# A change to a kernel

A Trainium2 kernel in raw Bass. Each change is traced through the code before it is run; then its result is given, and at the end why.

## The inputs

From the reference program:

~~~python
D_MODEL = 2048
BATCH = 1
SEQ = 256
DEPTH = 2
W_CONV = D_MODEL // 2
HEAD_DIM = 64
N_Q_HEADS = (D_MODEL // 2) // HEAD_DIM
N_KV_HEADS = N_Q_HEADS // 4
GQA_GROUP = N_Q_HEADS // N_KV_HEADS
W_ATT = N_Q_HEADS * HEAD_DIM
W_KV = N_KV_HEADS * HEAD_DIM
W_MIX = W_CONV + W_ATT
IN_SPLITS = [W_CONV, W_CONV, W_CONV, W_ATT, W_KV, W_KV, W_ATT]
W_IN = sum(IN_SPLITS)
CONV_WIDTH = 31
CONV_PAD = CONV_WIDTH // 2
WINDOW = 128
BLK = 128
NUM_BUCKETS = 32
MAX_DISTANCE = 128
PLE_DIM = 256
EPS = 1e-6
NEG = -1e30
DEPTH_2 = 1
D_MIX = D_MODEL
RWKV_HEAD = 64
RWKV_WIDTH = D_MIX // 2
RWKV_HEADS = RWKV_WIDTH // RWKV_HEAD
DECAY_LORA = 64
AAA_LORA = 64
GATE_LORA = 160
GN_EPS = 64e-5
QK_NOPE = 128
QK_ROPE = 64
V_HEAD = 128
MLA_WIDTH = D_MIX - RWKV_WIDTH
MLA_HEADS = MLA_WIDTH // V_HEAD
Q_LORA = 512
KV_LORA = 512
ROPE_THETA = 10000.0
Q_BLOCK = 128
D_FF = 5632
CONV_W = 3
NORM_EPS = 1e-6
NEG_INF = -1e30
D_IN = sum(IN_SPLITS_2)
_drawn_inputs = setup_inputs
def setup_inputs(seed=0):
    out = dict(first_inputs(seed))
    for name, value in second_inputs(seed + 1).items():
        if name != "x":
            out[name + "_2"] = value
    return out
def setup_inputs(seed=0):
    import zlib
    import numpy as np
    out = dict(_drawn_inputs(seed))
    spreads = {}
    factors = {'norm_g': 4.811,
     'conv_b': 3.686,
     'cln_g': 6.134,
     'cln_b': 7.198,
     'sink': 8.0,
     'pe_g': 3.612,
     'rwkv_w2_2': 32.399,
     'rwkv_k_k_2': 15.575,
     'rwkv_gn_w_2': 11.149,
     'rwkv_gn_b_2': 31.183,
     'mla_q_norm_g_2': 8.0,
     'mla_kv_norm_g_2': 5.586,
     'ffn_conv_b_2': 19.193,
     'rwkv_k_a_2': 3.38,
     'ffn_norm_g_2': 5.172}
    for name, (base, spread) in spreads.items():
        noise = np.random.default_rng([zlib.crc32(name.encode()), seed]).standard_normal(out[name].shape)
        drawn = base * np.exp(spread * noise) if base else spread * noise
        out[name] = jnp.asarray(drawn.astype(out[name].dtype))
    for name, factor in factors.items():
        out[name] = (out[name] * factor).astype(out[name].dtype)
    return out
~~~

## The kernel

This version passes the check below. Parts that the changes do not touch are left out, as marked.

~~~python
import numpy as np
from contextlib import ExitStack
import concourse.bass as bass
from concourse import mybir
F32 = mybir.dt.float32
F32R = mybir.dt.float32r
I32 = mybir.dt.int32
ALU = mybir.AluOpType
ACT = mybir.ActivationFunctionType
AX = mybir.AxisListType
P = 128
D = 2048
T = 256
KB = D // P
DEPTH = 2
HEADS, KV_HEADS, DH = 16, 4, 64
# ... lines 17 to 25 left out
MLA_H, NOPE, ROPE, VH = 8, 128, 64, 128
FF_KB = 5632 // P
FF_CHUNKS = (32, 12)
RW_B = 8
CH = 32
# ... lines 31 to 33 left out
IN2_UNITS = 35
# ... lines 35 to 47 left out
    at = 0
# ... lines 49 to 105 left out
def program(nc, xT, pT, weights, params, sinks, rel_bias, lora, positions, consts, onehot, band_mask, masks, inv_freq, table, chunk_mats, out):
    ctx = ExitStack()
    with ctx:
        word = 0
        def place(name, shape, dtype=F32, at=None):
            nonlocal word
            n = int(np.prod(shape[1:]))
            n = (n + 7) // 8 * 8
            if at is None:
                at, word = word, word + n
            assert 4 * (at + n) <= room, (name, at + n, room // 4)
            return nc.alloc_sbuf_tensor_at(name, list(shape), dtype, offset=base + 4 * at)
# ... lines 118 to 141 left out
        area = word
        opnd = [place("opA", [P, KB, 2 * T], F32R), place("opB", [P, KB, 2 * T], F32R)]
        arena = word
        arena_n = room // 4 - arena
        ps = ctx.enter_context(nc.psum_tensor("ps", [P, 8, 512], F32))
# ... lines 147 to 162 left out
        def spread(x, n, at=1):
            dims = [list(d) for d in x.ap]
# ... lines 165 to 200 left out
        def act_cross(act, u0, j, i, b, read, bank=None):
# ... lines 202 to 379 left out
        att_probsT = [place(f"probsT{x}", [P, 8, P], at=area + x * KB * 2 * T) for x in range(2)]
        att_keysT = [place(f"keysT{x}", [P, KV_HEADS, T], at=area + x * KB * 2 * T + 8 * P) for x in range(2)]
        fr_counts = {"p_in": 16, "p_hi": 1, "p_lo": 1, "gate": 24, "gated": 24, "y_first": 1, "sum_first": 1, "y_sum": 1,
                     "tok": 1, "v_read": 1, "k_read": 1,
                     "sink": 8, "scores": 8, "biased": 8, "top": 8, "neg": 8, "exps": 8, "probsT": 8, "probsT_read": 8,
                     "out": 8, "normed": 8, "mixed": 8, "hi": 8, "lo": 8,
                     "mean": 1, "centred": 1, "y_sq": 2, "var_mm": 2, "var": 1, "dev": 1, "inv": 1, "scaled": 1,
# ... lines 387 to 389 left out
        ml, wi, ch, no = {}, {}, {}, {}
        gs = {n: sig("gate_" + n) for n in ("g_hi", "g_lo", "g_rows", "w_hi", "stack", "stack_end")}
        def reuse_front_semaphores():
            over = iter(fr_sigs.values())
            for signals, names in ((ml, ("scores", "biased", "exps", "normed", "probsT", "probsT_read", "outT", "stored", "inverse")),
                                   (wi, ("tok", "tok_read", "sc", "masked", "G", "G_read", "aq", "aq_read", "ry", "ry_read", "mn", "mn_read", "ends", "held")),
# ... lines 396 to 400 left out
        def phase_front(l, u0, op, nxt, ready=None, summed=None):
# ... lines 402 to 422 left out
            def _(sp):
                def bias(h):
                    if h >= 2:
                        sp.wait_ge(*fr["biased"](h - 1))
                    row = table[2 * h:2 * h + 2, 0, :]
                    hankel = bass.AP(tensor=row.tensor, offset=row.offset + 1, ap=[[1, P], [512 * P, 2], [1, BAND]])
# ... lines 429 to 449 left out
            def _(act):
# ... lines 451 to 461 left out
                def exps(h):
                    s = st[:, h % 3, :]
                    act.wait_ge(*fr["top"](h + 1))
                    act.activation(s[:, 4:8], s[:, 0:4], ACT.Copy, scale=-1.0).then_inc(fr["neg"].sem, 1)
                    act.wait_ge(*fr["neg"](h + 1))
                    for x in range(4):
                        ins = act.activation(sm[:, x, :], sm[:, x, :], ACT.Exp, bias=s[:, 4 + x:5 + x], accum_out=s[:, 12 + x:13 + x])
                    ins.then_inc(fr["exps"].sem, 1)
                    if h + 1 < PAIRS:
                        act.wait_ge(*fr["exps"](h + 1))
                        put_sink(h + 1)
                def probs(h):
# ... lines 474 to 476 left out
                    act.activation(probsT[:, :, :], ps[:, 2:4, :], ACT.Copy).then_inc(fr["probsT_read"].sem, 1)
# ... lines 478 to 482 left out
                def affine(f):
                    y = ps[:, fin_bank[f % 2], 0:T]
                    if f == 0:
                        act.wait_ge(*fr["scaled"](1))
# ... lines 487 to 499 left out
                for m in range(46):
# ... lines 501 to 511 left out
                    if m == 7:
                        act.wait_ge(ev_done.sem, u0 + SLOTS.index(("k", 1)) + 3)
                        for x in range(2):
                            for e in range(2):
                                ins = act.activation(keysT[DH * e:DH * e + DH, x:x + 3:2, :], k_s[DH * x:DH * x + DH, :, :], ACT.Copy)
# ... lines 517 to 524 left out
                    if x == 2 and 0 <= h < PAIRS:
                        exps(h)
# ... lines 527 to 563 left out
            def _(v):
# ... lines 565 to 623 left out
                def biased(h):
# ... lines 625 to 630 left out
                    for e in range(2):
                        rows = bias_t[:, h % 2, e, 0:T]
                        dims = [list(d) for d in rows.ap]
                        both = bass.AP(tensor=rows.tensor, offset=rows.offset + T - 1, ap=[dims[0], [P, 2], [-1, T]])
                        ins = v.scalar_tensor_tensor(sm[:, 2 * e:2 * e + 2, 0:T], ps[:, 2 + e, :].rearrange("p (q t) -> p q t", q=2), DH ** -0.5, both,
                                                     ALU.mult, ALU.add)
                    ins.then_inc(fr["biased"].sem, 1)
                    v.wait_ge(*fr["biased"](h + 1))
                    v.tensor_reduce(s[:, 0:4], sm[:, :, :], axis=AX.X, op=ALU.max).then_inc(fr["top"].sem, 1)
                def normed(h):
                    s = st[:, h % 3, :]
                    v.wait_ge(*fr["exps"](h + 1))
# ... lines 643 to 669 left out
                for m in range(44):
# ... lines 671 to 674 left out
                    if x == 0 and 0 <= h < PAIRS:
                        biased(h)
# ... lines 677 to 697 left out
                    if m == 40:
# ... lines 699 to 701 left out
                        v.tensor_tensor(y_ln[:, :, :], y_ln[:, :, :], spread(ps[:, 5, 0:T], CB), ALU.mult).then_inc(fr["scaled"].sem, 1)
# ... lines 703 to 733 left out
            def _(pe):
                def scores(h):
# ... lines 736 to 739 left out
                    for qb in range(2):
                        for e in range(2):
                            r = slice(DH * e, DH * e + DH)
# ... lines 743 to 751 left out
                def values(h):
                    pe.wait_ge(*fr["probsT_read"](h + 1))
                    if h:
                        pe.wait_ge(*fr["mixed"](h))
                    for kb in range(2):
                        for e in range(2):
                            mm = pe.matmul(ps[DH * e:DH * e + DH, 4, T:2 * T], v_tok[:, kb, DH * (h // 2):DH * (h // 2) + DH],
# ... lines 759 to 826 left out
        e_raw = place("e_raw", [P, KB, T], at=arena)
        e_sqd, e_sumd = sig("e_sqd"), sig("e_sumd")
        e_sq = place("e_sq", [P, KB, T], at=arena + KB * T)
        sq2 = place("sq2", [P, 2, T], at=arena + 39 * T)
        ssq2 = place("ssq2", [P, 2, T], at=arena + 41 * T)
        in2_gain = place("in2_gain", [P, KB], at=arena + 43 * T + 64)
# ... lines 833 to 850 left out
        def phase_residual(u0, op, nxt, gain=None, gated=False, per_block=1, kb=KB, e_gain=None, e_front=None, squares=0, ready=None, flip=0, wide=False, order=None, early=None):
# ... lines 852 to 863 left out
            head = 4 if ready is not None else 0
# ... lines 865 to 872 left out
            def _(act):
# ... lines 874 to 910 left out
                else:
                    units(act, u0, n_units - 4 * last4, body, head=4 if squares else 0)
# ... lines 913 to 918 left out
            def _(v):
# ... lines 920 to 953 left out
                steps = (1 if nxt is not None or gain is not None else 0) + (1 if gated or wide else 0)
                if e_gain is not None:
                    units(v, u0, 8, body, link, steps * 4)
                    stat_dve(v, stat)
                    units(v, u0 + 8, 8, lambda j, i, m: body(j + 8, i, m + 8), link, steps * 4)
                else:
                    units(v, u0, n_units - 4 * last4, body, link, steps * 4 // per_block, head=4 if early is not None else 0)
# ... lines 961 to 988 left out
            def _(pe):
# ... lines 990 to 998 left out
                if e_gain is not None:
# ... lines 1000 to 1002 left out
                    units(pe, u0, 8, body, head=4)
                    body(8, 0, 8, (8, root_sum))
                    units(pe, u0 + 9, 7, lambda j, i, m: body(j + 9, i, m + 9))
                else:
                    units(pe, u0, n_units - 4 * last4, body, head=head)
                    if last4:
                        for m in range(n_units - 4, n_units):
                            body(m, 0, m)
            return stage
        second = area + 2 * KB * T
        uS = place("uS", [P, IN2_UNITS, T], at=arena)
        r_, k_, v_ = uS[:, 0:8, :], uS[:, 8:16, :], uS[:, 16:24, :]
        wa, g0, g1 = uS[:, 24, :], uS[:, 25, :], uS[:, 26, :]
        kpe = uS[64:128, 26, :]
        latent = uS[:, SHIFTED:IN2_UNITS, :]
        slot_block = [24, 25, 26] + [x + n for n in range(RW_B) for x in (8, 0, 16)] + list(range(SHIFTED, IN2_UNITS))
        a_gate = place("a_gate", [P, RW_B, T], at=area)
        kk = place("kk", [P, RW_B, T], at=area + 8 * T)
        bonus = place("bonus", [P, RW_B, T], at=area + 16 * T)
        inst = place("inst", [P, CH * CH], at=area + 24 * T)
        sol = place("sol", [P, CH, CH], at=area + 28 * T)
        lower = place("lower", [P, 32, P], at=area + 24 * T)
        c_q = place("c_q", [P, 4, 2 * T], F32R, at=second)
        sqm_q = place("sqm_q", [P, 4, T], at=second)
        vM = place("vM", [P, 2, 1024], at=second + 8 * T)
        qT = place("qT", [P, 12, T], at=second + 16 * T)
        cosT = place("cosT", [P, T], at=second + 28 * T)
        sinT = place("sinT", [P, T], at=second + 29 * T)
        causal = place("causal", [P, 3, P], at=second + 30 * T)
        kT = place("kT", [P, 8, T], at=arena + SHIFTED * T)
        spare = arena + IN2_UNITS * T
        lora_wa = place("lora_wa", [P, 1024], at=spare)
        compact = place("compact", [P, 32, CH], at=spare + 4 * T)
        c_kv = place("c_kv", [P, 4, 2 * T], F32R, at=spare)
        centre = place("centre", [P, P], at=arena + 24 * T)
# ... lines 1038 to 1043 left out
        k_mix = place("k_mix", [P, 2, T], at=area + 24 * T)
        e_pos = place("e_pos", [P, NCH, CH + 1], at=spare2 + 896)
# ... lines 1046 to 1052 left out
        rs1 = place("rs1", [P, T], at=area + 23 * T)
        decay, cs, k_sq, k_inv, rk = t1, t2, t3, ssq, sq
        mx = {n: sig("mix_" + n) for n in ("lora_in", "mask_in", "prev", "got", "wa", "g", "lora_mm", "lora_t", "sqr", "cs", "exps", "sums", "top", "ln",
# ... lines 1056 to 1067 left out
        def phase_mix(u0, op, ready, summed):
            mu = par_of("mu").rearrange("p (c o) -> p c o", o=1)
            last = u0 + IN2_UNITS - 1
            lat_bank = ((last - 1) % 2, T)
            gains = [par_of("kv_g"), par_of("q_g")]
            inst_ps = ps[:, 6:8, :].rearrange("p b (s t) -> p (b s) t", t=CH)
# ... lines 1074 to 1078 left out
            def _(sp):
                sp.dma_start(lora_wa[:, :], lora[:, 0, :]).then_inc(mx["lora_in"].sem, 16)
                sp.dma_start(msk[:, :, :], masks[:, 0:4, :]).then_inc(mx["mask_in"].sem, 16)
                sp.dma_start(eye2[:, :], masks[:, 5, 0:DH]).then_inc(mx["mask_in"].sem, 16)
                for j in range(IN2_UNITS + UP_UNITS - 1):
                    if j == IN2_UNITS + 5:
# ... lines 1085 to 1099 left out
                    if j == IN2_UNITS + 4:
                        sp.wait_ge(*mx["solved"](1))
                        sp.dma_start(chunk_mats, sol[:, :, :]).then_inc(mx["sol_out"].sem, 16)
                    if j == IN2_UNITS - 1:
# ... lines 1104 to 1106 left out
            def _(act):
                def lora_read(n):
# ... lines 1109 to 1114 left out
                    act.activation(a_gate[:, n, :], ps[:, 7, 0:T], ACT.Tanh, scale=0.5, bias=cols[:, 8 + n:9 + n]).then_inc(mx["lora_t"].sem, 1)
                    act.wait_ge(*mx["lora_t"](n + 1))
                    act.activation(k_mix[:, n % 2, :], a_gate[:, n, :], ACT.Identity, scale=cols[:, 16 + n:17 + n], bias=cols[:, 24 + n:25 + n])
                def key_square(n):
# ... lines 1119 to 1121 left out
                    act.activation(k_sq[:, 0:T], k_[:, n, :], ACT.Square, scale=par_of("k_k")[:, n:n + 1]).then_inc(mx["sqr"].sem, 1)
                def decays(n):
# ... lines 1124 to 1126 left out
                    act.activation(e_pos[:, :, 1:CH + 1], cs[:, 0:T].rearrange("p (c t) -> p c t", t=CH), ACT.Exp)
                    act.activation(e_neg[:, :], cs[:, 0:T], ACT.Exp, scale=-1.0).then_inc(mx["exps"].sem, 1)
# ... lines 1129 to 1157 left out
                def swap_halves(a):
                    o = 32 * (a ^ 1)
                    if a >= 2:
                        act.activation(swapped[32 * a:32 * a + 32, 4, :], uS[o:o + 32, 26, :], ACT.Copy)
                    act.activation(swapped[32 * a:32 * a + 32, 0:4, :], qT[o:o + 32, 8:12, :], ACT.Copy).then_inc(mx["swap"].sem, 1)
                for j in range(IN2_UNITS):
# ... lines 1164 to 1196 left out
                act_split(act, u0, IN2_UNITS)
# ... lines 1198 to 1201 left out
                act_split(act, u0, IN2_UNITS + 1)
# ... lines 1203 to 1205 left out
                act_split(act, u0, IN2_UNITS + 2)
# ... lines 1207 to 1210 left out
                act_split(act, u0, IN2_UNITS + 3)
                evict(3)
                act_split(act, u0, IN2_UNITS + 4)
# ... lines 1214 to 1220 left out
                act_split(act, u0, IN2_UNITS + 5)
# ... lines 1222 to 1227 left out
                act_split(act, u0, IN2_UNITS + 6)
# ... lines 1229 to 1233 left out
            def _(pool):
                pool.wait_ge(lo_done.sem, last + 4)
                for m in range(3, UP_UNITS):
# ... lines 1237 to 1240 left out
                    pool_split(pool, u0, IN2_UNITS + m - LEAD)
# ... lines 1242 to 1244 left out
            def _(v):
# ... lines 1246 to 1250 left out
                link(v.memset(reset[:, 0:T:CH], 0.0))
                link(v.memset(sol[:, :, :].rearrange("p s t -> p (s t)")[:, 0:CH * CH:CH + 1], 1.0))
# ... lines 1253 to 1267 left out
                def shifted(j):
# ... lines 1269 to 1276 left out
                    v.scalar_tensor_tensor(uS[:, c, :], t0[:, 0:T], mu[:, c, :], ps[:, 6, 0:T], ALU.mult, ALU.add).then_inc(mx["got"].sem, 1)
                def direct(j):
                    u = u0 + j
                    v.wait_ge(mm_done.sem, u + 1)
                    v.tensor_tensor(uS[:, slot_block[j], :], ps[:, u % 2, 0:T], rs[:, :], ALU.mult).then_inc(ev_done.sem, 1)
# ... lines 1282 to 1292 left out
                def keys(n):
                    v.wait_ge(*mx["inv"](n + 1))
                    v.wait_ge(*mx["got"](6 + 3 * n))
                    link(v.scalar_tensor_tensor(kk[:, n, :], k_[:, n, :], par_of("k_k")[:, n:n + 1], k_inv[:, :], ALU.mult, ALU.mult))
                    v.wait_ge(*mx["sqr"](n + 1))
                    link(v.tensor_tensor(k_[:, n, :], k_[:, n, :], k_mix[:, n % 2, :], ALU.mult))
                    v.scalar_tensor_tensor(rk[:, :], r_[:, n, :], par_of("r_k")[:, n:n + 1], k_[:, n, :], ALU.mult, ALU.mult).then_inc(mx["rk"].sem, 1)
                    link(v.scalar_tensor_tensor(a_gate[:, n, :], a_gate[:, n, :], 1.0, kk[:, n, :], ALU.add, ALU.mult))
                    v.wait_ge(*mx["exps"](n + 1))
                    v.wait_ge(*mx["rk"](n + 1))
                    v.tensor_tensor(k_[:, n, :], k_[:, n, :], e_neg[:, :], ALU.mult)
                    v.scalar_tensor_tensor(a_gate[:, n, :], a_gate[:, n, :], 0.5, e_neg[:, :], ALU.mult, ALU.mult)
                def scaled(n):
                    chunks = r_[:, n, :].rearrange("p (c t) -> p c t", t=CH)
                    v.tensor_tensor(chunks, chunks, e_pos[:, :, 1:CH + 1], ALU.mult)
                    v.tensor_copy(pc[:, n, :], e_pos[:, :, CH])
                    chunks = kk[:, n, :].rearrange("p (c t) -> p c t", t=CH)
                    v.scalar_tensor_tensor(chunks, chunks, -1.0, e_pos[:, :, 0:CH], ALU.mult, ALU.mult).then_inc(mx["ready"].sem, 1)
                def lower_of(n):
# ... lines 1312 to 1314 left out
                    for c in range(4):
                        rows = slice(CH * c, CH * c + CH)
                        src = ps[rows, 4:6, 0:T].rearrange("p h (s t) -> p h s t", s=2)[:, :, :, CH * c:CH * c + CH]
                        dst = compact[rows, 4 * n:4 * n + 4, :].rearrange("p (s h) t -> p h s t", h=2)
                        mask = spread(spread(msk[rows, 0, CH * c:CH * c + CH], 2), 2)
                        ins = v.tensor_tensor(dst, src, mask, ALU.mult)
                    ins.then_inc(mx["low_got"].sem, 1)
                def solve(a, b):
                    for t in range(a, b):
                        rows, n = t + 1, CH - 1 - t
                        p3 = ps[:, 5, 0:rows * n].rearrange("p (j s) -> p j s", s=n)
                        link(v.tensor_tensor(p3, spread(sol[:, 0:rows, t], n, 2), spread(inst_ps[:, t, t + 1:CH], rows), ALU.mult))
                        dst = sol[:, 0:rows, t + 1:CH]
                        ins = v.tensor_tensor(dst, p3, dst, ALU.add)
                        if t == CH - 2:
# ... lines 1330 to 1351 left out
                for j in range(SHIFTED):
# ... lines 1353 to 1371 left out
                    if j >= 3 and part == 1:
                        key_norm(n)
                        if n:
                            scaled(n - 1)
# ... lines 1376 to 1380 left out
                scaled(RW_B - 1)
                link(v.scalar_tensor_tensor(centre[:, :], head_ones[:, :], -1.0 / DH, ident[:, :], ALU.mult, ALU.add))
# ... lines 1383 to 1427 left out
                solve(16, CH - 1)
# ... lines 1429 to 1444 left out
            def _(pe):
                def lora_of(n):
                    c = slice(n * P, n * P + P)
# ... lines 1448 to 1463 left out
                def lower_pe(n):
# ... lines 1465 to 1467 left out
                    for sc in range(2):
                        t = slice(sc * P, sc * P + P)
                        for h in range(2):
                            r = slice(DH * h, DH * h + DH)
                            mm = pe.matmul(ps[:, 4 + h, sc * P:sc * P + P], a_gate[r, n, t], kk[r, n, t], start=True, stop=True)
# ... lines 1473 to 1483 left out
                for j in range(IN2_UNITS):
# ... lines 1485 to 1501 left out
                for m in range(UP_UNITS):
                    u = u0 + IN2_UNITS + m
# ... lines 1504 to 1509 left out
                    for b in range(up_blocks[m]):
# ... lines 1511 to 1513 left out
                        if m in (1, 2):
                            for k in range(4):
                                hi, lo = (c_kv[:, k, y * T + b * P:y * T + b * P + P] for y in (0, 1))
                                w = slice(512 * k, 512 * k + 512)
# ... lines 1518 to 1533 left out
        def head_sums(pe, src, h):
            for b in range(2):
                mm = pe.matmul(ps[:, 5 + b, :], head_ones[:, :], src[:, 4 * b:4 * b + 4, h * P:h * P + P], start=True, stop=True)
            mm.then_inc(rw_p.sem, 1)
        sums = ps[:, 5:7, :].rearrange("p b (c t) -> p (b c) t", c=4)
        sq_, rstd = uS[:, 0:8, :], uS[:, 16:24, :]
        rw_a, rw_v, rw_p = sig("rwkv_a"), sig("rwkv_v"), sig("rwkv_p")
# ... lines 1541 to 1546 stand in the diff
        tokA = place("tokA", [P, 2, 2, 2, P], at=idle_raw)
        tokV = place("tokV", [P, 2, 2, P], at=idle_raw + 4 * T)
        aq = place("aq", [P, 2, 2, P], at=idle_raw + 6 * T)
        step_m = place("step_m", [P, RW_B, 2, 4, DH], at=area + 24 * T)
        step_n = uS[:, 8:24, :].rearrange("p (s n) t -> p s n t", s=2)
        def phase_mixers(u_next, op):
            scale = (NOPE + ROPE) ** -0.5
            items = [(pair, sc) for pair in range(RW_B) for sc in range(2)]
            head = [slice(DH * h, DH * h + DH) for h in range(2)]
            mine = (1, 5)
# ... lines 1557 to 1559 left out
            def _(sp):
# ... lines 1561 to 1564 left out
                sp.wait_ge(*ml["scores"](MLA_H))
# ... lines 1566 to 1569 left out
            def _(pool):
                def ends_of(pair):
# ... lines 1572 to 1575 left out
                    factor = spread(pc[:, pair, :], CH, 2).rearrange("p (s c) t -> p s c t", s=2)
                    for x, src in enumerate((a_gate, k_)):
                        ins = pool.tensor_tensor(ends[pair % 3][:, :, x, :].rearrange("p s (c t) -> p s c t", t=CH),
                                                 src[:, pair, :].rearrange("p (s c t) -> p s c t", s=2, t=CH), factor, ALU.mult)
# ... lines 1580 to 1603 left out
            def _(pe):
                def tokens(n):
                    pair, sc = items[n]
                    t = slice(sc * P, sc * P + P)
                    if n:
                        pe.wait_ge(*wi["tok_read"](n))
                    else:
                        pe.wait_ge(*mx["padded"](1))
                        pe.wait_ge(*blk_ev(22))
                    if n >= 4 and sc == 0:
                        pe.wait_ge(*wi["held"](4 * (pair - 2) + 1))
                    if sc == 0:
                        pe.wait_ge(*wi["ends"](pair + 1))
                    for x, src in enumerate((kk[:, pair, t], v_[:, pair, t], ends[pair % 3][:, sc, 0, :], ends[pair % 3][:, sc, 1, :])):
# ... lines 1618 to 1644 stand in the diff
                    if n in (0, RW_B):
                        pe.wait_ge(*mx["sol_rest" if n else "sol_in"](64))
                    pe.wait_ge(*wi["G_read"](n + 1))
                    for h in range(2):
                        mm = pe.matmul(ps[:, mine[y], P + P * h:2 * P + P * h], lower[:, 4 * pair + 2 * y + h, :], tokA[:, pair % 2, y, h, :], start=True, stop=True)
                    mm.then_inc(wi["aq"].sem, 1)
                def reads(n):
# ... lines 1652 to 1657 stand in the diff
                        pe.matmul(ps[head[h], b, 3 * P:4 * P], aq[:, y, h, DH:P], s[:, h, 0, :], start=True, stop=False)
                    for h in range(2):
# ... lines 1660 to 1671 stand in the diff
                        for b, o, s, h in tiles:
                            pe.matmul(ps[head[h], b, o:o + DH], aq[s, y, h, 0:DH], e[s, 0, head[h]], start=True, stop=True)
                        for b, o, s, h in tiles:
                            pe.matmul(ps[head[h], b, o + DH:o + P], e[s, 0, head[h]], aq[s, y, h, DH:P], start=True, stop=False)
                        for b, o, s, h in tiles:
                            mm = pe.matmul(ps[head[h], b, o + DH:o + P], e[s, 1, head[h]], v[s, head[h]], start=False, stop=True)
                    mm.then_inc(wi["mn"].sem, 1)
                def scores(h):
                    if h:
                        pe.wait_ge(*ml["biased"](h))
# ... lines 1682 to 1688 left out
                    mm.then_inc(ml["scores"].sem, 1)
                def turned(h):
                    pe.wait_ge(*ml["normed"](h + 1))
                    if h:
                        pe.wait_ge(*ml["probsT_read"](h))
# ... lines 1694 to 1696 left out
                    mm.then_inc(ml["probsT"].sem, 1)
                def values(h):
                    pe.wait_ge(*ml["probsT_read"](h + 1))
                    if h:
                        pe.wait_ge(*ml["stored"](h))
                    pe.wait_ge(*wi["held"](4 * h + 3))
                    pe.matmul(ps[:, 0, 0:T], vM[:, 0, h * P:h * P + P], pTm[:, h % 2, 0:2, :], start=True, stop=False)
                    mm = pe.matmul(ps[:, 0, P:T], vM[:, 1, h * P:h * P + P], pTm[:, h % 2, 2, :], start=False, stop=True)
                    mm.then_inc(ml["outT"].sem, 1)
                tokens(0)
                within_scores(0)
# ... lines 1708 to 1733 stand in the diff
            @stage.scalar
            def _(act):
                def exps(h):
                    s = st[:, h % 3, :]
                    act.wait_ge(*ml["biased"](h + 1))
                    act.activation(smm[:, h % 2, 0, :], smm[:, h % 2, 0, :], ACT.Exp, scale=-1.0, bias=s[:, 4:5], accum_out=s[:, 8:9])
                    act.activation(smm[:, h % 2, 1:3, :], smm[:, h % 2, 1:3, :], ACT.Exp, scale=-1.0, bias=s[:, 5:6], accum_out=s[:, 9:10]).then_inc(ml["exps"].sem, 1)
                def scaled(h):
                    s = st[:, h % 3, :]
                    act.wait_ge(*ml["inverse"](h + 1))
                    act.activation(smm[:, h % 2, 0, :], smm[:, h % 2, 0, :], ACT.Copy, scale=s[:, 10:11])
                    act.activation(smm[:, h % 2, 1:3, :], smm[:, h % 2, 1:3, :], ACT.Copy, scale=s[:, 11:12]).then_inc(ml["normed"].sem, 1)
                def store(h):
                    act.wait_ge(*ml["outT"](h + 1))
                    act.activation(y_mla[:, h, :], ps[:, 0, 0:T], ACT.Copy).then_inc(ml["stored"].sem, 1)
                def probs(h):
                    act.wait_ge(*ml["probsT"](h + 1))
                    if h >= 2:
                        act.wait_ge(*ml["outT"](h - 1))
                    act.activation(pTm[:, h % 2, :, :], ps[:, 7, 0:3 * P].rearrange("p (x k) -> p x k", x=3), ACT.Copy).then_inc(ml["probsT_read"].sem, 1)
                def tokens_read(n):
                    pair, y = items[n]
                    act.wait_ge(*wi["tok"](n + 1))
                    act.activation(tokA[:, pair % 2, y, :, 0:DH], ps[:, 2, 0:P].rearrange("p (h d) -> p h d", h=2), ACT.Copy)
                    act.activation(tokV[:, pair % 2, y, :], ps[:, 2, P:2 * P], ACT.Copy)
                    act.activation(ends[pair % 3][:, y, :, :], ps[:, 2, 2 * P:4 * P].rearrange("p (x d) -> p x d", x=2), ACT.Copy).then_inc(wi["tok_read"].sem, 1)
                def keyed_read(n):
                    pair, y = items[n]
                    act.wait_ge(*wi["G"](n + 1))
                    act.activation(tokA[:, pair % 2, y, :, DH:P], ps[:, mine[y], 0:P].rearrange("p (h d) -> p h d", h=2), ACT.Copy).then_inc(wi["G_read"].sem, 1)
                def solved_read(n):
                    pair, y = items[n]
                    act.wait_ge(*wi["aq"](n + 1))
                    act.activation(aq[:, y, :, :], ps[:, mine[y], P:3 * P].rearrange("p (h d) -> p h d", h=2), ACT.Copy).then_inc(wi["aq_read"].sem, 1)
                def step_out(pair, c):
                    act.wait_ge(*wi["mn_read"](4 * pair + c + 1))
                    act.activation(step_n[:, :, pair, c * DH:c * DH + DH], ps[:, step_bank[c], 0:2 * P].rearrange("p (y w) -> p y w", y=2)[:, :, DH:P],
# ... lines 1771 to 1782 left out
                        act.wait_ge(*no["lora"](16))
                    else:
                        act.wait_ge(*wi["sc"](RW_B))
                        act.wait_ge(*wi["ends"](RW_B))
                    act.activation((gw_hi, gw_stack)[x][:, :], lora_g[:, x, :], ACT.Copy).then_inc(gs["w_hi"].sem, 1)
                def mla_high(x):
# ... lines 1789 to 1813 stand in the diff
                        mla_high(0)
                    if s == RW_B - 1:
                        gate_weights(0)
# ... lines 1817 to 1822 stand in the diff
                for c in range(4):
                    step_out(RW_B - 1, c)
                store(MLA_H - 1)
                act.wait_ge(*ml["stored"](MLA_H))
                mla_high(1)
            @stage.vector
            def _(v):
                link = dve_chain.start(v)
                def biased(h):
                    s = st[:, h % 3, :]
                    v.wait_ge(*ml["scores"](h + 1))
                    if h >= 2:
                        v.wait_ge(*ml["probsT"](h - 1))
# ... lines 1836 to 1838 left out
                    v.tensor_reduce(s[:, 5:6], smm[:, h % 2, 1:3, :].rearrange("p x k -> p (x k)"), axis=AX.X, op=ALU.min).then_inc(ml["biased"].sem, 1)
                def finished(h):
                    s = st[:, h % 3, :]
                    v.wait_ge(*ml["exps"](h + 1))
                    v.reciprocal(s[:, 10:12], s[:, 8:10]).then_inc(ml["inverse"].sem, 1)
                def masked(n):
                    pair, y = items[n]
                    v.wait_ge(*wi["sc"](pair + 1))
                    if n >= 4:
                        v.wait_ge(*wi["ry"](n - 3))
                    for h in range(2):
                        blocks = ps[:, 3 + h, 96 * y:96 * y + 96].rearrange("p (x t) -> p x t", x=3)
                        ins = v.tensor_tensor(scm[:, pair % 2, y, h, :, :].rearrange("p x (c t) -> p x c t", t=CH), spread(blocks, 4, 2),
                                              msk[:, 1:4, :].rearrange("p x (c t) -> p x c t", t=CH), ALU.mult)
                    ins.then_inc(wi["masked"].sem, 1)
                def reads(n):
                    pair, y = items[n]
                    t = slice(y * P, y * P + P)
                    v.wait_ge(*wi["ry"](n + 1))
                    v.tensor_tensor(r_[:, pair, t], ps[:, mine[y], 0:P], r_[:, pair, t], ALU.add)
                    v.tensor_copy(kk[:, pair, t], ps[:, mine[y], 3 * P:4 * P]).then_inc(wi["ry_read"].sem, 1)
                def step_in(pair, c):
                    if c == 0:
                        v.wait_ge(*wi["mn"](pair + 1))
                    for y in range(2):
                        ins = v.scalar_tensor_tensor(step_m[:, pair, y, c, :], eye2[:, :], pc[:, pair, 4 * y + c:4 * y + c + 1],
                                                     ps[:, step_bank[c], P * y:P * y + DH], ALU.mult, ALU.add)
# ... lines 1866 to 1868 left out
                    v.tensor_tensor(g_lo[:, :], g0, g_hi[:, :].bitcast(F32), ALU.subtract)
                    v.tensor_tensor(g_stack[64:96, :], g1[0:32, :], g_stack[0:32, :].bitcast(F32), ALU.subtract).then_inc(gs["g_lo"].sem, 1)
                def gate_weights_low():
                    v.wait_ge(*gs["w_hi"](1))
                    v.tensor_tensor(gw_lo[:, :], lora_g[:, 0, :], gw_hi[:, :].bitcast(F32), ALU.subtract)
                v.wait_ge(*mx["causal_in"](32))
# ... lines 1875 to 1895 stand in the diff
                link.end()
            return stage
        state = place("state", [P, 2, 2, RW_B, DH], at=second + 8 * T)[:, :, 0, :, :]
        lora_g = place("lora_g", [P, 2, 1024], at=arena + SHIFTED * T)
        gw_lo = place("gw_lo", [P, 1024], F32R, at=arena + SHIFTED * T)
        gw_hi = place("gw_hi", [P, 1024], F32R, at=spare2 + 320)
        g_hi = place("g_hi", [P, T], F32R, at=spare2 + 64)
        g_lo = place("g_lo", [P, T], F32R, at=arena + 25 * T)
        g_stack = place("g_stack", [P, T], F32R, at=word_rows + 3 * T + 3 * (T + 8))
        gw_stack = place("gw_stack", [P, 1024], F32R, at=area + 4 * T)
        gate_w = place("gate_w", [P, RW_B, T], at=area)
# ... lines 1907 to 1912 left out
        def phase_chain(u_next, op):
# ... lines 1914 to 1920 left out
            def _(act):
# ... lines 1922 to 1924 left out
                for x in range(RW_B // 2):
                    if x == RW_B // 2 - 1:
                        act.wait_ge(*ch["y_read"](3))
                        act.activation(half(sq_, 0), half(kk, 0), ACT.Square).then_inc(no["sq"].sem, 1)
# ... lines 1929 to 1934 left out
                act.activation(half(rstd, 0), sums, ACT.Ln, scale=1.0 / DH, bias=small[:, 6:7]).then_inc(no["ln"].sem, 1)
# ... lines 1936 to 1938 left out
            def _(pe):
# ... lines 1940 to 1954 left out
                pe.wait_ge(*ml["stored"](MLA_H))
                for c in range(1, NCH):
# ... lines 1957 to 1959 left out
                    for todo in ("next", "y"):
                        if todo == "next" and c == NCH - 1:
                            continue
                        for pair in range(RW_B):
                            for h in range(2):
                                r = slice(DH * h, DH * h + DH)
                                s = state[r, c % 2, pair, :]
                                if todo == "next":
                                    mm = pe.matmul(ps[r, 2, pair * DH:pair * DH + DH], step_m[r, pair, c // 4, c % 4, :], s, start=True, stop=True)
                                else:
                                    mm = pe.matmul(ps[r, 4, pair * CH:pair * CH + CH], s, r_[r, pair, c * CH:c * CH + CH], start=True, stop=True)
# ... lines 1971 to 1982 left out
            def _(v):
                v.wait_ge(*wi["held"](4 * RW_B))
                v.wait_ge(*ml["outT"](MLA_H - 1))
                v.tensor_copy(state[:, 1, :, :], step_n[:, 0, :, 0:DH]).then_inc(ch["state"].sem, 1)
# ... lines 1987 to 1989 left out
                for c in range(1, NCH):
                    if c < NCH - 1:
                        v.wait_ge(*ch["next"](c))
                        v.tensor_tensor(state[:, (c + 1) % 2, :, :], ps[:, 2, :].rearrange("p (b d) -> p b d", b=RW_B),
                                        step_n[:, c // 4, :, c % 4 * DH:c % 4 * DH + DH], ALU.add).then_inc(ch["state"].sem, 1)
                    v.wait_ge(*ch["y"](c))
                    dst = kk[:, :, c * CH:c * CH + CH]
# ... lines 1997 to 2003 left out
                    if c == 6:
                        v.wait_ge(*ch["y_read"](3))
                        link(v.tensor_tensor(half(gate_w, 0), half(gate_w, 0), half(kk, 0), ALU.mult))
                link.end()
            return stage
        def phase_norm(u_next, op):
# ... lines 2010 to 2025 left out
            def _(act):
                act.wait_ge(*ch["y_read"](NCH - 1))
                act.activation(half(sq_, 1), half(kk, 1), ACT.Square).then_inc(no["sq"].sem, 1)
                act.activation(small[:, 3:4], small[:, 7:8], ACT.Ln)
                act.wait_ge(*rw_p(2))
                act.activation(half(rstd, 1), sums, ACT.Ln, scale=1.0 / DH, bias=small[:, 6:7]).then_inc(no["ln"].sem, 1)
# ... lines 2032 to 2037 left out
            def _(v):
                link = dve_chain.start(v)
                v.wait_ge(*ch["y_read"](NCH - 1))
                link(v.tensor_tensor(half(gate_w, 1), half(gate_w, 1), half(kk, 1), ALU.mult))
# ... lines 2042 to 2059 left out
        def phase_ffn_up(u0, blocks, c0, op, ready=None, summed=None):
# ... lines 2061 to 2071 left out
            def _(act):
# ... lines 2073 to 2080 left out
                units(act, u0, n_units, body, head=4)
            @stage.vector
            def _(v):
# ... lines 2084 to 2107 left out
                units(v, u0, n_units, body, link, 2 * (3 + 4), head=4)
                link.end()
            @stage.tensor
            def _(pe):
# ... lines 2112 to 2117 left out
                units(pe, u0, n_units, body, head=4)
            return stage
        tail = {n: sig("tail_" + n) for n in ("turned", "factor", "scaled")}
        y_tok = place("y_tok", [P, 2, 1024], at=area)
        def phase_out(summed, squared):
            parts = ((8, 9), (9, 10), (10, 12), (12, 14), (14, 16))
            stat, new = stat_here(), h_new.ahead(len(parts))
            turned, factor, scaled = (tail[n].ahead(m) for n, m in (("turned", 4), ("factor", 1), ("scaled", 4)))
# ... lines 2126 to 2149 left out
            def _(act):
# ... lines 2151 to 2153 left out
                for x in range(2):
                    for q in range(2):
                        act.wait_ge(*turned(2 * x + q + 1))
                        act.activation(y_tok[:, x, 512 * q:512 * q + 512], ps[:, 2 + 2 * x + q, :], ACT.Copy, scale=st[:, 0, 2 + x:3 + x]).then_inc(scaled.sem, 1)
# ... lines 2158 to 2165 left out
            def _(sp):
                def store_turned(n):
                    sp.wait_ge(*scaled(n + 1))
# ... lines 2169 to 2203 left out
        u += IN2_UNITS + UP_UNITS
# ... lines 2205 to 2233 left out
def _lay_out(x):
    units = np.zeros((NU, P, UNIT), np.float32)
    at = 0
# ... lines 2237 to 2259 left out
    w = x["mla_w_ukv_2"][0].reshape(4 * P, MLA_H, 2, P)
# ... lines 2261 to 2300 left out
    consts[2, :DH, :DH] = consts[2, DH:, DH:] = 1.0
# ... lines 2302 to 2313 left out
def _heads(w):
    w = w.reshape(w.shape[0], MLA_H, NOPE + ROPE)
    return np.concatenate([w[:, :, :NOPE].reshape(-1, MLA_H * NOPE), w[:, :, NOPE:].reshape(-1, MLA_H * ROPE)], 1)
def _masks():
    s, t = np.arange(P)[:, None], np.arange(P)[None, :]
    same = s // CH == t // CH
# ... lines 2320 to 2325 left out
    m[:DH, 5, :DH] = m[DH:, 5, :DH] = np.eye(DH)
    return m
def kernel(**inputs):
# ... lines 2329 to 2335 left out
    chunk_mats = nc.dram_tensor("chunk_mats_dram", (P, CH, CH), F32).ap()
# ... lines 2337 to 2342 left out
~~~

## The check

Each version is built for the chip and then run in the instruction-level simulator with its race detector on. The run must end, and the outputs must be finite and agree with the reference within bounds. A version can fail by a data race, a semaphore race, a deadlock, NaN or inf, wrong values, a read of memory that it has not written, or a refusal by the build. The simulator fills memory that was never written with NaN and refuses most reads of bytes that still belong to an earlier tile.

## Change 1, to the kernel above

~~~diff
--- before.py
+++ after.py
@@ -1541,6 +1541,7 @@
         smm = place("smm", [P, 2, 3, P], at=word_rows)
         pTm = place("pTm", [P, 2, 3, P], at=word_rows + 3 * T)
         y_mla = place("y_mla", [P, MLA_H, T], at=spare)
+        span = place("span", [P, arena - area], at=area + 8 * T)
         idle_hi, idle_raw = RING * UNIT, UNIT
         ends = [place(f"ends{x}", [P, 2, 2, P], at=at) for x, at in enumerate((idle_hi, idle_hi + 2 * T, second + 28 * T))]
         scm = place("scm", [P, 2, 2, 2, 3, P], at=idle_hi + 4 * T)
@@ -1618,27 +1619,34 @@
                         dst = ps[:, 2, x * P:x * P + P]
                         mm = pe.matmul(dst, src, centre[:, :], start=True, stop=True) if x == 1 else pe.transpose(dst, src, ident[:, :])
                     mm.then_inc(wi["tok"].sem, 1)
+                def kk_and_r(rows, pair, t):
+                    one = span[rows, pair * T + t.start:pair * T + t.stop]
+                    dims = [list(d) for d in one.ap]
+                    return bass.AP(tensor=one.tensor, offset=one.offset, ap=[dims[0], [arena - area - 8 * T, 2], dims[1]])
                 def within_scores(pair):
                     if pair:
                         pe.wait_ge(*wi["masked"](2 * pair))
                     else:
                         pe.wait_ge(*blk_ev(24))
                     for y in range(2):
-                        for x, (w, z) in enumerate(((a_gate, r_), (k_, kk), (k_, r_))):
+                        for x, w in enumerate((a_gate, k_)):
                             at = 96 * y + 32 * x
                             for c in range(4):
                                 t = slice(y * P + CH * c, y * P + CH * c + CH)
                                 for h in range(2):
-                                    mm = pe.matmul(ps[CH * c:CH * c + CH, 3 + h, at:at + CH], w[head[h], pair, t], z[head[h], pair, t], start=True, stop=True)
+                                    z = kk_and_r(head[h], pair, t) if x else r_[head[h], pair, t]
+                                    mm = pe.matmul(ps[CH * c:CH * c + CH, 3 + h, at:at + CH + CH * x], w[head[h], pair, t], z, start=True, stop=True)
                     mm.then_inc(wi["sc"].sem, 1)
                 def keyed_values(n):
                     pair, y = items[n]
                     pe.wait_ge(*wi["masked"](n + 1))
                     pe.wait_ge(*wi["tok_read"](n + 1))
-                    if n >= 2:
-                        pe.wait_ge(*wi["ry_read"](n - 1))
+                    if n >= 4:
+                        pe.wait_ge(*wi["ry_read"](n - 3))
                     for h in range(2):
-                        mm = pe.matmul(ps[:, mine[y], DH * h:DH * h + DH], scm[:, pair % 2, y, h, 1, :], tokV[:, pair % 2, y, DH * h:DH * h + DH], start=True, stop=True)
+                        for c in range(4):
+                            t = slice(CH * c, CH * c + CH)
+                            mm = pe.matmul(ps[t, mine[y], DH * h:DH * h + DH], scm[t, pair % 2, y, h, 1, t], tokV[t, pair % 2, y, DH * h:DH * h + DH], start=True, stop=True)
                     mm.then_inc(wi["G"].sem, 1)
                 def solved(n):
                     pair, y = items[n]
@@ -1652,6 +1660,8 @@
                     pair, y = items[n]
                     b, s = mine[y], scm[:, pair % 2, y, :, :, :]
                     pe.wait_ge(*wi["aq_read"](n + 1))
+                    if n + 2 < 2 * RW_B:
+                        pe.wait_ge(*wi["G_read"](n + 3))
                     for h in range(2):
                         pe.matmul(ps[head[h], b, 0:P], aq[:, y, h, 0:DH], s[:, h, 0, :], start=True, stop=True)
                     for h in range(2):
@@ -1660,12 +1670,11 @@
                         mm = pe.matmul(ps[head[h], b, 3 * P:4 * P], tokV[:, pair % 2, y, head[h]], s[:, h, 2, :], start=False, stop=True)
                     mm.then_inc(wi["ry"].sem, 1)
                 def steps(pair):
+                    pe.wait_ge(*ml["probsT_read"](pair + 1))
                     if pair:
                         pe.wait_ge(*ml["stored"](pair))
-                    else:
-                        pe.wait_ge(*ml["probsT_read"](1))
-                    if pair + 1 == RW_B:
-                        pe.wait_ge(*ml["probsT_read"](MLA_H))
+                    if pair + 1 < RW_B:
+                        pe.wait_ge(*ml["biased"](pair + 2))
                     for y in range(2):
                         e, v = ends[pair % 3][:, y, :, :], tokV[:, pair % 2, y, :]
                         tiles = [(step_bank[c], P * y, slice(CH * c, CH * c + CH), h) for h in range(2) for c in range(4)]
@@ -1708,26 +1717,28 @@
                 tokens(1)
                 pe.wait_ge(ev_done.sem, u_next + 2)
                 scores(0)
+                keyed_values(0)
+                keyed_values(1)
+                within_scores(1)
                 for s in range(RW_B):
                     more = s + 1 < RW_B
-                    keyed_values(2 * s)
-                    keyed_values(2 * s + 1)
-                    if s:
-                        steps(s - 1)
                     solved(2 * s)
                     solved(2 * s + 1)
                     if more:
                         tokens(2 * s + 2)
                         scores(s + 1)
-                        within_scores(s + 1)
+                        tokens(2 * s + 3)
+                    if s + 2 < RW_B:
+                        within_scores(s + 2)
+                    if more:
+                        keyed_values(2 * s + 2)
+                        keyed_values(2 * s + 3)
                     reads(2 * s)
-                    if more:
-                        tokens(2 * s + 3)
-                    reads(2 * s + 1)
                     turned(s)
                     if s:
                         values(s - 1)
-                steps(RW_B - 1)
+                    reads(2 * s + 1)
+                    steps(s)
                 pe.wait_ge(*ch["mla_lo"](1))
                 early_products(pe, u_next, 0, range(8, 12), op)
                 values(MLA_H - 1)
@@ -1789,25 +1800,28 @@
                     act.activation(op[:, 8 + 4 * x:12 + 4 * x, 0:T], y_mla[:, 4 * x:4 * x + 4, :], ACT.Copy).then_inc(ch["mla_hi"].sem, 1)
                 tokens_read(0)
                 tokens_read(1)
+                keyed_read(0)
+                keyed_read(1)
+                exps(0)
+                scaled(0)
                 for s in range(RW_B):
                     more = s + 1 < RW_B
-                    keyed_read(2 * s)
-                    keyed_read(2 * s + 1)
-                    exps(s)
                     if s:
                         step_out(s - 1, 0)
                     solved_read(2 * s)
-                    solved_read(2 * s + 1)
                     if s:
                         step_out(s - 1, 1)
+                    solved_read(2 * s + 1)
                     if more:
                         tokens_read(2 * s + 2)
-                    scaled(s)
                     if s:
                         step_out(s - 1, 2)
                         step_out(s - 1, 3)
                     if more:
                         tokens_read(2 * s + 3)
+                        keyed_read(2 * s + 2)
+                        keyed_read(2 * s + 3)
+                        exps(s + 1)
                     if s == RW_B - 2:
                         act.wait_ge(*ml["scores"](MLA_H))
                         act.wait_ge(*ml["stored"](4))
@@ -1817,6 +1831,8 @@
                     probs(s)
                     if s:
                         store(s - 1)
+                    if more:
+                        scaled(s + 1)
                     if s in (2, 3):
                         gate_rows(s - 2)
                 gate_weights(1)
@@ -1875,21 +1891,27 @@
                 masked(0)
                 masked(1)
                 biased(0)
+                masked(2)
+                masked(3)
+                finished(0)
                 for s in range(RW_B):
                     more = s + 1 < RW_B
                     if s:
                         for c in range(4):
                             step_in(s - 1, c)
-                    finished(s)
+                        reads(2 * s - 1)
                     if more:
                         biased(s + 1)
-                        masked(2 * s + 2)
                     reads(2 * s)
+                    if s + 2 < RW_B:
+                        masked(2 * s + 4)
                     if more:
-                        masked(2 * s + 3)
-                    reads(2 * s + 1)
+                        finished(s + 1)
+                    if s + 2 < RW_B:
+                        masked(2 * s + 5)
                     if s == 2:
                         gate_low()
+                reads(2 * RW_B - 1)
                 gate_weights_low()
                 for c in range(4):
                     step_in(RW_B - 1, c)
~~~

### Trace

1. The diff, hunk by hunk.
- New SBUF view `span` at `area + 8 * T`, `arena - area` words long.
- `kk_and_r`, and `within_scores` merging `k_`×`kk` and `k_`×`r_` into one 64-column matmul (banks 3, 4).
- `keyed_values`: four 32×32 matmuls per head into `mine[y]` (banks 1, 5); its wait goes from `ry_read(n - 1)` to `ry_read(n - 3)`.
- `reads` (PE): new wait `G_read(n + 3)`.
- `steps`: waits `probsT_read(pair + 1)`, `stored(pair)`, `biased(pair + 2)`.
- PE, ACT and DVE loops: `keyed_values`, `within_scores`, `masked`, `exps` and `scaled` move one trip earlier; `steps(s)` closes trip s; DVE `reads(2 * s - 1)` moves after `step_in(s - 1, ...)`.

2. Does `span` reach both tensors? `opA` and `opB` take 16·512 words each, so `arena - area` = 16384. `kk` starts at `area` + 2048 and `r_` at `arena`, a distance of 14336 words, which equals `arena - area - 8 * T`. The last element is 14336 + 7·256 + 255 = 16383, inside the row of 16384. The step moves along the partition and is below the 32768 that the Trainium skill's SBUF page says does not fit. The bytes are those written as `kk` and `r_`. This closes.

3. Does the merged matmul keep the columns? For x = 1, `at` = 96y + 32 with width 64: `kk` goes to block 1 and `r_` to block 2, as before. For x = 0 the width is 32. Head h uses bank 3 + h, so the two 64-row tiles stay in different banks. This closes.

4. Is the split of `keyed_values` the same product? `masked` spreads one 32-column block over four chunks and multiplies by `msk[:, 1:4]`. `_masks` builds `same = s // CH == t // CH`; the fill lines are left out, but a block-diagonal mask fits the chunk layout. Row tile c writes output quadrant c only, so different row tiles never meet in one bank × quadrant. `steps` already starts operands at partition 96 and `within_scores` already starts outputs there.

5. Ring buffers. `masked(2s+4)` overwrites `scm[s % 2]` and waits `ry(2s+1)`, so PE `reads(2s)` has ended; `masked(2s+5)` waits `ry(2s+2)`. `tokens_read(2s+2)` overwrites `tokV[(s+1) % 2]` after `tok(2s+3)`, behind `steps(s-1)` on the PE. `solved_read(2s)` overwrites `aq` after `aq(2s+1)`, also behind `steps(s-1)`. These close.

6. Can the three queues block? Prologue: `within_scores(1)` waits `masked(2)`, met by DVE `masked(0)` and `masked(1)`; DVE `masked(2)` then waits `sc(2)`. Trip s = 3: `keyed_values(8)` needs `masked(9)` (DVE trip 2), `tok_read(9)` (ACT trip 3) and `ry_read(5)`, which is `reads(4)` of DVE trip 2. `keyed_values(9)` needs `ry_read(6)`, which is `reads(5)` in DVE trip 3 after `step_in(2, ...)`, fed by `steps(2)` of PE trip 2. PE `reads(6)` needs `G_read(9)`, from `keyed_read(8)` in ACT trip 3. `turned(3)` needs `normed(4)`, from `scaled(3)` in ACT trip 2. `steps(3)` needs `biased(5)`, `probsT_read(4)` and `stored(3)`, all fed by earlier PE work. Last trip: `reads(14)` and `reads(15)` skip the G wait, and `steps(7)` skips the biased wait. No cycle appears in the printed waits.

7. Bank `mine[y]`, columns 0:P. `keyed_values(n)` now stands before PE `reads(n-2)`, so the last result there is that of `reads(n-4)`, drained at `ry_read(n-3)`. PE `reads(n)` then overwrites G of n + 2, guarded by `G_read(n + 3)`. ACT `solved_read(2s)` reads columns P:3P of the same bank; `keyed_values(2s+2)` waits `tok_read(2s+3)`, which the strict-FIFO ACT queue sets after both `solved_read` calls of the trip. This closes.

8. What keeps `solved` apart from DVE `reads`? `solved(n)` writes `ps[:, mine[y], P + P * h:2 * P + P * h]`. Its printed waits are `sol_in`/`sol_rest` at n = 0 and 8, and `G_read(n + 1)`. DVE `reads(n-2)` reads columns 0:P and 3P:4P of that same bank. Before the change, `keyed_values(n)` preceded `solved(n)` and waited `ry_read(n - 1)`, exactly the drain of `reads(n-2)`. That protection has gone from this place.

9. Trip s = 1, n = 3, bank 5. PE order: `reads(1)`, `steps(0)`, `solved(2)`, `solved(3)`. DVE order at trip 1: `step_in(0, 0..3)`, then `reads(1)`, which waits `ry(2)` and reads `ps[:, 5, 0:P]` and `ps[:, 5, 3 * P:4 * P]`. `step_in(0, 0)` waits `mn(1)`, the end of `steps(0)`. So once `steps(0)` finishes, the PE may run straight into `solved(3)`, while DVE has eight `step_in` operations and then the bank 5 reads ahead.

10. Does any wait before `solved(3)` cover it indirectly? `G_read(4)` comes from `keyed_read(3)`, whose `keyed_values(3)` has no ry wait because n < 4. `steps(0)` waits `probsT_read(1)` and `biased(2)`; `biased(1)` stands in DVE trip 0, before `reads(1)`. At a middle trip, s = 4, `solved(9)` waits `G_read(10)`; `keyed_values(9)` waited only `ry_read(6)`, whereas `reads(7)` posts `ry_read(8)`. `steps(3)` waits `biased(5)`, posted in DVE trip 3, before `reads(7)` in trip 4. No chain exists.

11. The even bank shows the same gap: `solved(8)` against DVE `reads(6)`. There `reads(6)` follows `biased(4)`, so `steps(3)`'s wait on `biased(5)` does not cover it. More PE work stands between, but that is not an order.

12. Does it matter that the columns differ? The bytes are disjoint, so a byte-level view sees no overlap. The Trainium skill's PSUM page says a TensorE write and a VectorE read of one bank × quadrant at the same time collide even at disjoint columns, and that guarding must go by bank × quadrant. Both accesses cover all 128 partitions. The code respects this elsewhere: `step_out` waits `mn_read` although it reads other columns than `step_in`.

13. The other banks. `steps(s)` needs `tokens(2s+3)` drained if bank 2 is a step bank; `keyed_values(2s+3)` already waited `tok_read(2s+4)`. The values of `step_bank` and part of the waits in `scores` and `turned` are left out.

14. Weighing: arithmetic, ring reuse and progress hold. The relaxed ry wait leaves `solved(2s+1)` unordered with DVE `reads(2s-1)` in bank 5 from s = 1 on, and the even bank likewise. The forecast is a PSUM bank conflict. The remaining doubt is whether the check counts disjoint columns of one bank as a race.

Verdict before the run: it fails with a data race (chance of passing: 35 in 100).

### Result

The version read memory that it had not written, or went out of bounds.

~~~text
RuntimeError: Attempt to read data for sbuf tensor span_137 (id: 95) accessed memory that's potentially conflicting with
  - uS_101 (line 117, 
~~~

## Trying a fix

The message names a read through `span_137` of memory that conflicts with `uS_101`; it is cut after "line 117, ". Only `kk_and_r` reads through `span`. At pair 0 its second run starts 14336 words past `area + 8 * T`, at `arena`, so it fetches `r_`, written through `uS`. Its first run fetches bytes written through `kk`. Step 2 proved equal addresses, but bytes stay with the tensor that wrote them. The merged matmul set this off. A repair has to read each operand through the tensor that wrote it. Two 32-column matmuls do that. No other printed line reads `span`. Steps 8 to 12 name a second gap: `solved(n)` needs `ry_read(n - 1)`, mended here too.

~~~diff
--- before.py
+++ after.py
@@ -1542,5 +1542,4 @@
         pTm = place("pTm", [P, 2, 3, P], at=word_rows + 3 * T)
         y_mla = place("y_mla", [P, MLA_H, T], at=spare)
-        span = place("span", [P, arena - area], at=area + 8 * T)
         idle_hi, idle_raw = RING * UNIT, UNIT
         ends = [place(f"ends{x}", [P, 2, 2, P], at=at) for x, at in enumerate((idle_hi, idle_hi + 2 * T, second + 28 * T))]
@@ -1620,8 +1619,4 @@
                         mm = pe.matmul(dst, src, centre[:, :], start=True, stop=True) if x == 1 else pe.transpose(dst, src, ident[:, :])
                     mm.then_inc(wi["tok"].sem, 1)
-                def kk_and_r(rows, pair, t):
-                    one = span[rows, pair * T + t.start:pair * T + t.stop]
-                    dims = [list(d) for d in one.ap]
-                    return bass.AP(tensor=one.tensor, offset=one.offset, ap=[dims[0], [arena - area - 8 * T, 2], dims[1]])
                 def within_scores(pair):
                     if pair:
@@ -1630,11 +1625,10 @@
                         pe.wait_ge(*blk_ev(24))
                     for y in range(2):
-                        for x, w in enumerate((a_gate, k_)):
+                        for x, (w, z) in enumerate(((a_gate, r_), (k_, kk), (k_, r_))):
                             at = 96 * y + 32 * x
                             for c in range(4):
                                 t = slice(y * P + CH * c, y * P + CH * c + CH)
                                 for h in range(2):
-                                    z = kk_and_r(head[h], pair, t) if x else r_[head[h], pair, t]
-                                    mm = pe.matmul(ps[CH * c:CH * c + CH, 3 + h, at:at + CH + CH * x], w[head[h], pair, t], z, start=True, stop=True)
+                                    mm = pe.matmul(ps[CH * c:CH * c + CH, 3 + h, at:at + CH], w[head[h], pair, t], z[head[h], pair, t], start=True, stop=True)
                     mm.then_inc(wi["sc"].sem, 1)
                 def keyed_values(n):
@@ -1653,4 +1647,6 @@
                     if n in (0, RW_B):
                         pe.wait_ge(*mx["sol_rest" if n else "sol_in"](64))
+                    if n >= 2:
+                        pe.wait_ge(*wi["ry_read"](n - 1))
                     pe.wait_ge(*wi["G_read"](n + 1))
                     for h in range(2):
~~~

Every operand of `within_scores` is now read through the tensor that wrote it, and the three 32-column blocks keep their places. The new wait puts `solved(n)` after the vector reads of the same bank. Its risk is a deadlock: `solved(2s+3)` needs `reads(2s+1)`, behind `step_in(s, ...)`, which `steps(s)` feeds one trip earlier, so the printed queues advance. Left-out waits in `gate_low` or `scores`, or an order lost by the reordering, weigh more. Chance of passing: 77 in 100.

The patched version passed the check.

The run confirms that reading `kk` and `r_` through their own tensors ends the refusal and that the added wait leaves the program able to finish; it was not made on a chip. The wait was not tested alone, so the second fault is not proven by a run. For the refused read the patch changes only the tensor names and the number of instructions, not the values fetched. Given up is the merged matmul: `within_scores` issues 48 matmuls a pair instead of 32. The rest of the reordering stays. The `ry_read(n - 3)` wait in `keyed_values` is now redundant, since `solved(n - 2)` waits for the same count earlier in that queue.

## Why change 1 failed

The rule is the stated check: most reads of bytes that still belong to an earlier tensor are refused, whatever the address, and this matmul's read was. Before the change each operand was read under the name that wrote it. For this read only the checker objects; the later step stays inside the partition, as the Trainium skill's SBUF page requires. A chip run of it was not made.

The gap at `solved` goes by bank × quadrant, and `ry_read(n - 1)` in `keyed_values` closed it before.

The trace in hindsight. Step 2 went wrong. Its numbers hold, and so does "The bytes are those written as `kk` and `r_`"; false for this check is the "This closes" after it, which assumes that matching addresses suffice. It never asked who writes under the name `span`: every printed use is a read, and the check's own description gave the answer before the run.

Steps 8 to 12 named another fault, which nothing printed contradicts. The first run stopped at the `span` read, and the patched version passed with the wait for `ry_read(n - 1)` already in `solved`, so no run showed that fault by itself. Step 14 made that fault the forecast and did not weigh the read, which step 2 had closed.

To carry over. When a change lays a new tensor over existing buffers, check who writes under the new name before its first read; correct addresses do not satisfy a check that tracks bytes by tensor.
